# A change to a kernel

A Trainium2 kernel in Tile. Each change is traced through the code before it is run; then its result is given, and at the end why.

## The inputs

From the reference program:

~~~python
D_MODEL = 2048
BATCH = 1
SEQ = 256
DEPTH = 1
PLE_DIM = 256
N_HEADS = 16
HEAD_DIM = 128
D_ATTN = N_HEADS * HEAD_DIM
D_RNN = ((4 * D_MODEL // 3 + 255) // 256) * 256
N_RNN_BLOCKS = 16
RNN_BLOCK = D_RNN // N_RNN_BLOCKS
CONV_WIDTH = 4
LRU_C = 8.0
D_FF = ((8 * D_MODEL + 3 * 256 - 1) // (3 * 256)) * 256
Q_BLOCK = 128
EPS = 1e-6
IN_WIDTHS = (D_RNN, D_RNN, D_ATTN, D_ATTN, D_ATTN, D_MODEL, D_MODEL)
D_IN = sum(IN_WIDTHS)
IN_SPLIT_POINTS = tuple(int(v) for v in np.cumsum(IN_WIDTHS)[:-1])
DEPTH_2 = 2
D_MIX = D_MODEL
A_HEADS = 4
A_HEAD_DIM = 128
A_QK_HALF = A_HEAD_DIM // 2
D_A = A_HEADS * A_HEAD_DIM
B_HEADS = 8
B_HEAD_DIM = 128
D_B = B_HEADS * B_HEAD_DIM
DILATED_PATTERNS = ((128, 1), (512, 4), (2048, 16))
D_C = D_MIX - D_A - D_B
CONV_WIDTH_2 = 31
BLOCK = 128
N_BUCKETS = 32
MAX_DISTANCE = 2048
N_ATTN_HEADS = A_HEADS + B_HEADS
ALPHA = (2 * DEPTH_2) ** 0.25
BETA = (8 * DEPTH_2) ** -0.25
EPS_2 = 1e-5
D_IN_2 = sum(IN_SIZES)
def setup_inputs(seed=0):
    out = dict(first_inputs(seed))
    for name, value in second_inputs(seed + 1).items():
        if name != "x":
            out[name + "_2"] = value
    return out
def setup_inputs(seed=0):
    import zlib
    import numpy as np
    out = dict(_drawn_inputs(seed))
    spreads = {}
    factors = {'g_mix': 5.259,
     'b_rg_a': 8.0,
     'b_rg_x': 8.0,
     'q_gain': 8.0,
     'k_gain': 8.0,
     'g_ffn': 4.262,
     'g_ple': 27.907,
     'diff_lambda_2': 6.755,
     'diff_head_gain_2': 43.367,
     'conv_b_2': 8.0,
     'conv_ln_g_2': 41.856,
     'conv_ln_b_2': 38.124}
    for name, (base, spread) in spreads.items():
        noise = np.random.default_rng([zlib.crc32(name.encode()), seed]).standard_normal(out[name].shape)
        drawn = base * np.exp(spread * noise) if base else spread * noise
        out[name] = __import__('jax').numpy.asarray(drawn.astype(out[name].dtype))
    for name, factor in factors.items():
        out[name] = (out[name] * factor).astype(out[name].dtype)
    return out
~~~

## The kernel

This version passes the check below. Parts that the changes do not touch are left out, as marked.

~~~python
import math
from collections import deque
from contextlib import ExitStack
import numpy as np
import concourse.bass as bass
from concourse import mybir
from concourse._compat import with_exitstack
F32 = mybir.dt.float32
F32R = mybir.dt.float32r
AF = mybir.ActivationFunctionType
OP = mybir.AluOpType
AX = mybir.AxisListType
T = 256
D = 2048
KD = D // 128
D_RNN = 2816
KR = D_RNN // 128
RNN_BLOCK = 176
H1 = 16
D_FF = 5632
KF = D_FF // 128
EPS = 1e-6
EPS_2 = 1e-5
LRU_C = 8.0
DEPTH_2 = 2
A_H, B_H = 4, 8
TAPS = 31
ALPHA = (2 * DEPTH_2) ** 0.25
N_BUCKETS = 32
MAX_DISTANCE = 2048
NEG = -1e30
G = 8
LA = 3
N_CHUNKS = 7852
NT = -(-N_CHUNKS // G)
COL_XR, COL_GR, COL_Q, COL_K, COL_V, COL_GA, COL_GB = 0, 22, 44, 60, 76, 92, 108
C2_AQ, C2_AK, C2_AV, C2_AG = 0, 4, 8, 12
C2_BQ, C2_BK, C2_BV, C2_BG = 16, 24, 32, 40
C2_CU, C2_CGLU, C2_CG = 48, 52, 56
VW = 512
VEC = {}
def _vec_layout():
    at = 0
    for name, n in (
        ("g_mix", KD), ("conv_w", 4 * KR), ("conv_b", KR), ("b_rg_a", KR), ("b_rg_x", KR),
        ("lru_lambda", KR), ("q_gain", 1), ("k_gain", 1), ("g_ffn", KD), ("g_ple", KD),
        ("head_gain0", 1), ("head_gain1", 1), ("dw0", 4 * TAPS), ("dw1", 4 * TAPS),
        ("cb0", 4), ("cb1", 4), ("clg0", 4), ("clg1", 4), ("clb0", 4), ("clb1", 4),
        ("ln0", 2 * KD), ("ln1", 2 * KD), ("lam0", 256), ("lam1", 256),
    ):
        VEC[name] = (at, n)
        at += n
    return at
NV = _vec_layout()
def rg_span(m):
    lo = (m * 128) // RNN_BLOCK * RNN_BLOCK
    hi = min(((m * 128 + 127) // RNN_BLOCK + 1) * RNN_BLOCK, D_RNN)
    return range(lo // 128, (hi - 1) // 128 + 1)
@with_exitstack
def hybrid_kernel(ctx, tc, wst, xin, pin, vec, cst, relb, onehot, out, order):
    nc = tc.nc
    V, S, PE = nc.vector, nc.scalar, nc.tensor
    fix = ctx.enter_context(tc.tile_pool(name="fix", bufs=1))
    pool = ctx.enter_context(tc.tile_pool(name="pool", bufs=1))
    wp = ctx.enter_context(tc.tile_pool(name="wp", bufs=1))
    ps = ctx.enter_context(tc.tile_pool(name="ps", bufs=1, space=bass.MemoryType.PSUM))
    dram = ctx.enter_context(tc.tile_pool(name="dram", bufs=1, space=bass.MemoryType.DRAM))
    ctx.enter_context(tc.manual_schedule(engines={mybir.EngineType.PE}))
    SETS = {AF.Ln: "natural_log_exp_and_others", AF.Exp: "natural_log_exp_and_others",
            AF.Sigmoid: "sigmoid_and_others", AF.Tanh: "sigmoid_and_others",
            AF.Silu: "silu_and_others", AF.Sqrt: "sqrt_and_others",
            AF.Gelu_apprx_tanh: "gelu_apprx_tanh_and_others"}
    epoch = {"set": None, "ins": []}
    after = mybir.DependencyInfo(mybir.DependencyClass.NoSync, mybir.DependencyReason.DATA)
    def act(o, i, func, **kw):
        if func not in SETS:
            return S.activation(o, i, func, **kw)
        if SETS[func] != epoch["set"]:
            p = S.preload_act_table_set(SETS[func]).ins
            for q in epoch["ins"]:
                tc.add_manual_dep(p, q.name, after, reason="table order")
            epoch["set"], epoch["ins"] = SETS[func], [p]
        r = S.activation(o, i, func, **kw)
        tc.add_manual_dep(r.ins, epoch["ins"][0].name, after, reason="table order")
        epoch["ins"].append(r.ins)
        return r
    uid = [0]
    def nm(s):
        uid[0] += 1
        return f"{s}_{uid[0]}"
    def ct(dt=F32, cols=256):
        return pool.tile([128, cols], dt, name=nm("c"), tag="c", bufs=107)
    def wt(cols=384):
        return pool.tile([128, cols], F32, name=nm("w"), tag="w", bufs=11)
    def st(cols=2):
        return pool.tile([128, cols], F32, name=nm("s"), tag="s", bufs=24)
    def pm(cols=256):
        return ps.tile([128, cols], F32, name=nm("pm"), tag="mm", bufs=4)
    def pa(cols=512):
        return ps.tile([128, cols], F32, name=nm("pa"), tag="at", bufs=2)
    def pst(cols=512):
        return ps.tile([128, cols], F32, name=nm("pst"), tag="st", bufs=2)
    x = fix.tile([128, KD, T], F32, name="x")
    sv = fix.tile([128, NV], F32, name="sv")
    cs = fix.tile([128, 640], F32, name="cs")
    gm = fix.tile([128, KD], F32, name="gm")
# ... lines 107 to 110 left out
    onesD = fix.tile([128, 128], F32, name="onesD")
    ones5 = fix.tile([128, 128], F32, name="ones5")
    ones1 = fix.tile([128, 128], F32, name="ones1")
    negones = fix.tile([128, 128], F32, name="negones")
    e6 = fix.tile([128, 1], F32, name="e6")
    e5 = fix.tile([128, 1], F32, name="e5")
    one = fix.tile([128, 1], F32, name="one")
# ... lines 118 to 121 left out
    def vcol(name, j=0):
        at, n = VEC[name]
        assert j < n
        return sv[:, at + j:at + j + 1]
    hi_t, lo_t = {}, {}
    state = {"prep": LA + 1}
    def prep(t):
        raw = wp.tile([128, G * 128], F32, name=nm("raw"), tag="raw", bufs=LA + 2)
        nc.sync.dma_start(raw, wst[t])
        h = wp.tile([128, G * 128], F32R, name=nm("whi"), tag="whi", bufs=LA + 1)
        lo = wp.tile([128, G * 128], F32R, name=nm("wlo"), tag="wlo", bufs=LA + 1)
        n = 2 if t == 0 else 1
        for j in range(n):
            s = slice(j * G * 128 // n, (j + 1) * G * 128 // n)
            with tc.high_priority():
                act(h[:, s], raw[:, s], AF.Copy)
                V.tensor_tensor(lo[:, s], raw[:, s], h[:, s].bitcast(F32), op=OP.subtract)
        hi_t[t], lo_t[t] = h, lo
    def wnext(key, kr, mc, n=1):
        i = len(order)
        t, c = divmod(i, G)
        assert c + n <= G
        while state["prep"] <= min(t + LA, NT - 1):
            prep(state["prep"])
            state["prep"] += 1
        for j in range(n):
            order.append((key, kr, mc + j))
        for old in [o for o in hi_t if o < t]:
            del hi_t[old], lo_t[old]
        s = slice(c * 128, (c + n) * 128)
        return hi_t[t][:, s], lo_t[t][:, s]
    def mm3(o, w, a, first, last):
        wh, wl = w
        ah, al = a
        PE.matmul(o, wh, ah, start=first, stop=False)
        PE.matmul(o, wh, al, start=False, stop=False)
        PE.matmul(o, wl, ah, start=False, stop=last)
    sides = deque()
    def nothing():
        pass
    def side(n=1):
        for _ in range(n):
            if sides:
                sides.popleft()()
    def flush():
        while sides:
            sides.popleft()()
    def proj(key, mc, ops, krs=None, cols=256):
        o = pm(cols)
        krs = list(krs if krs is not None else range(len(ops)))
        for j, (kr, a) in enumerate(zip(krs, ops)):
            mm3(o, wnext(key, kr, mc), a, j == 0, j == len(ops) - 1)
        return o
    def proj4(keys, ops, cols=256, hooks={}):
        os = [pm(cols) for _ in keys]
        for kr, a in enumerate(ops):
            if kr in hooks:
                hooks[kr]()
            for o, (key, mc) in zip(os, keys):
                mm3(o, wnext(key, kr, mc), a, kr == 0, kr == len(ops) - 1)
        return os
    def vproj(key, mc, ops, scale_cols, sides_between=True):
        os = [pm(512) for _ in range(2)]
        for kr, (ah, al) in enumerate(ops):
            wh, wl = wnext(key, kr, mc, 4)
            first, last = kr == 0, kr == len(ops) - 1
            for b, o in enumerate(os):
                tb = slice(b * 128, (b + 1) * 128)
                PE.matmul(o, ah[:, tb], wh, start=first, stop=False)
                PE.matmul(o, ah[:, tb], wl, start=False, stop=False)
                PE.matmul(o, al[:, tb], wh, start=False, stop=last)
            if sides_between and kr % 4 == 3:
                side()
        v = []
        for b, o in enumerate(os):
            row = []
            for j in range(2):
                t = ct()
                src = o[:, j * 256:(j + 1) * 256]
                if scale_cols is None:
                    act(t, src, AF.Copy)
                else:
                    act(t, src, AF.Copy, scale=scale_cols[:, b:b + 1])
                row += [t[:, 0:128], t[:, 128:256]]
            v.append(row)
        return v
    def split(src):
        h, lo = ct(F32R), ct(F32R)
        act(h, src, AF.Copy)
        V.tensor_tensor(lo, src, h.bitcast(F32), op=OP.subtract)
        return h, lo
    def split_g(src, gcol):
        h, lo = ct(F32R), ct(F32R)
        act(h, src, AF.Copy, scale=gcol)
        V.scalar_tensor_tensor(lo, src, gcol, h.bitcast(F32), op0=OP.mult, op1=OP.subtract)
        return h, lo
    def rsqrt(ms, eps, mk):
        y0, s = mk(), mk()
        act(y0, ms, AF.Ln, bias=eps_t[eps])
        act(y0, y0, AF.Exp, scale=-0.5)
        epoch["ins"].append(act(s, y0, AF.Square).ins)
        V.scalar_tensor_tensor(s, ms, eps, s, op0=OP.add, op1=OP.mult)
        V.tensor_scalar(s, s, -0.5, 1.5, op0=OP.mult, op1=OP.add)
        V.tensor_tensor(y0, y0, s, op=OP.mult)
        return y0
    def add_sq(acc, src, first, E=V):
        if first:
            return act(acc, src, AF.Square)
        t = ct()
        r = act(t, src, AF.Square)
        E.tensor_tensor(acc, acc, t, op=OP.add)
        return r
    def rms_scale(acc):
        p = pst()
        PE.matmul(p[:, :256], onesD, acc, start=True, stop=True)
        return rsqrt(p[:, :256], EPS, ct)
    for t in range(KD // 2):
        if t <= LA:
            prep(t)
        nc.sync.dma_start(x[:, 2 * t:2 * t + 2], xin[:, 2 * t:2 * t + 2])
    ops, acc = [], ct()
    for k in range(KD):
        h, lo = ct(F32R), ct(F32R)
        V.tensor_scalar(h, x[:, k], gm[:, k:k + 1], None, op0=OP.mult)
        behind = V.scalar_tensor_tensor(lo, x[:, k], gm[:, k:k + 1], h.bitcast(F32), op0=OP.mult, op1=OP.subtract)
        ops.append((h, lo))
        with tc.high_priority():
            behind_s = add_sq(acc, x[:, k], k == 0, nc.gpsimd)
    rr = {}
    def late_loads():
        nc.sync.dma_start(sv, vec)
        nc.sync.dma_start(cs, cst[:, :640])
    def token_scale():
        rr["R"] = rms_scale(acc)
        pc = pst()
        for b in range(2):
            PE.matmul(pc[:, 2 * b:2 * b + 2], acc[:, b * 128:(b + 1) * 128], onesD[:, 0:2], start=True, stop=True)
        rr["Rc"] = rsqrt(pc[:, 0:4:2], EPS, st)
    first4 = proj4([("w_in", COL_XR), ("w_in", COL_GR), ("w_in", COL_XR + 1), ("w_in", COL_GR + 1)], ops,
                   hooks={3: late_loads, 13: token_scale})
    R, Rc = rr["R"], rr["Rc"]
    sp = pool.tile([128, KR], F32, name="sp")
    cneg = pool.tile([128, KR], F32, name="cneg")
    cpos = pool.tile([128, KR], F32, name="cpos")
# ... lines 266 to 270 left out
    qscale = pool.tile([128, 1], F32, name="qscale")
# ... lines 272 to 276 left out
    V.tensor_tensor(sp, sp, cpos, op=OP.add)
    V.tensor_scalar(cneg, sp, -LRU_C, None, op0=OP.mult)
    V.tensor_scalar(cpos, sp, LRU_C, None, op0=OP.mult)
    nlams, gcols = [], []
    for layer in range(DEPTH_2):
        lam_init = 0.8 - 0.6 * math.exp(-0.3 * layer)
        nlam, gcol = fix.tile([128, 1], F32, name=f"nlam{layer}"), fix.tile([128, 1], F32, name=f"gcol{layer}")
# ... lines 284 to 289 left out
        V.tensor_tensor(nlam, ls[:, 1:2], ls[:, 0:1], op=OP.subtract)
        V.tensor_scalar(nlam, nlam, -lam_init, None, op0=OP.add)
        V.tensor_scalar(gcol, vcol(f"head_gain{layer}"), 1.0 - lam_init, None, op0=OP.mult)
        nlams.append(nlam)
        gcols.append(gcol)
    stack.close()
    xc, xcs, gr, rt, it, yr = {}, {}, {}, {}, {}, {}
    def xr_job(m):
        o = first4[2 * m] if m < 2 else proj("w_in", COL_XR + m, ops)
        pad = wt(259)
        V.memset(pad[:, 0:3], 0.0)
        with tc.high_priority():
            V.tensor_tensor(pad[:, 3:259], o, R, op=OP.mult)
        c = ct()
        V.tensor_scalar(c, pad[:, 0:256], vcol("conv_w", m), vcol("conv_b", m), op0=OP.mult, op1=OP.add)
        for k in range(1, 4):
            V.scalar_tensor_tensor(c, pad[:, k:k + 256], vcol("conv_w", k * KR + m), c, op0=OP.mult, op1=OP.add)
        xc[m], xcs[m] = c, split(c)
    def gr_job(m):
        o = first4[2 * m + 1] if m < 2 else proj("w_in", COL_GR + m, ops)
        gr[m] = ct()
        with tc.high_priority():
            V.tensor_tensor(gr[m], o, R, op=OP.mult)
    def rg_job(m):
        span = rg_span(m)
        for key, d, b in (("rg_a", rt, "b_rg_a"), ("rg_x", it, "b_rg_x")):
            o = proj(key, m, [xcs[k] for k in span], span)
            d[m] = ct()
            with tc.high_priority():
                act(d[m], o, AF.Copy)
        for k in [k for k in xcs if all(k not in rg_span(mm) for mm in range(m + 1, KR))]:
            del xcs[k]
    at = {}
    def lru(ms):
        tt = {}
        def sig(ms):
            for m in ms:
                act(rt[m], rt[m], AF.Sigmoid, bias=vcol("b_rg_a", m))
                act(it[m], it[m], AF.Sigmoid, bias=vcol("b_rg_x", m))
        def tanh():
            for m in ms:
                tt[m] = ct()
                act(tt[m], rt[m], AF.Tanh, scale=cpos[:, m:m + 1])
                V.tensor_tensor(it[m], it[m], xc.pop(m), op=OP.mult)
        def decay():
            for m in ms:
                act(rt[m], rt[m], AF.Exp, scale=cneg[:, m:m + 1])
                s = ct()
                act(s, rt[m], AF.Square)
                V.scalar_tensor_tensor(tt[m], s, 1.0, tt[m], op0=OP.add, op1=OP.mult)
        def gelu():
            for m in ms:
                act(gr[m], gr[m], AF.Gelu_apprx_tanh)
        def root():
            for m in ms:
                act(tt[m], tt[m], AF.Sqrt)
                V.tensor_tensor(it[m], it[m], tt[m], op=OP.mult)
        def scan(ms):
            for m in ms:
                V.tensor_tensor_scan(tt[m], rt[m], it[m], initial=0.0, op0=OP.mult, op1=OP.add)
                V.tensor_tensor(gr[m], gr[m], tt[m], op=OP.mult)
                yr[m] = split(gr[m])
                del gr[m], rt[m], it[m], tt[m]
        h = (len(ms) + 1) // 2
        sides.extend([lambda: sig(ms[:h]), lambda: sig(ms[h:]), tanh, decay, gelu, root,
                      lambda: scan(ms[:h]), lambda: scan(ms[h:])])
    ready, batch = 0, []
    for m in range(KR):
# ... lines 358 to 361 left out
        while ready < KR and rg_span(ready)[-1] <= m - (m < KR - 1):
            rg_job(ready)
            side()
            batch.append(ready)
            ready += 1
            if len(batch) == 4 or ready == KR:
                lru(tuple(batch))
                batch = []
    assert ready == KR
    gates = {}
    def gate_job(m, col):
        o = proj("w_in", col + m, ops)
        t = ct()
        with tc.high_priority():
            V.tensor_tensor(t, o, R, op=OP.mult)
        gates[m] = t
    for m in range(KD):
        gate_job(m, COL_GA)
        side()
    flush()
    for m in range(KD):
        act(gates[m], gates[m], AF.Sigmoid)
    yrl = [yr.pop(m) for m in range(KR)]
    for m in range(KD):
        o = proj("w_rnn_out", m, yrl)
        V.tensor_tensor(gates[m], o, gates[m], op=OP.mult)
    mixr = dict(gates)
    gates.clear()
    del yrl
    def head_norm(src, gcol):
        s = ct()
        act(s, src, AF.Square)
        p = pst()
        PE.matmul(p[:, :256], ones1, s, start=True, stop=True)
        return p
    def head_job(col, gcol):
        o = proj("w_in", col, ops)
        q = ct()
        with tc.high_priority():
            V.tensor_tensor(q, o, R, op=OP.mult)
        s = ct()
        act(s, q, AF.Square)
        def fin():
            p = pst()
            PE.matmul(p[:, :256], ones1, s, start=True, stop=True)
            r = rsqrt(p[:, :256], EPS, ct)
            V.scalar_tensor_tensor(q, q, gcol, r, op0=OP.mult, op1=OP.mult)
        return q, fin
    yo = {}
    def stick_stages(h, q, k, v0, v1):
        d = {}
        def s1():
            p = pa()
            PE.matmul(p[:, 0:256], k[:, 0:128], q, start=True, stop=True)
            PE.matmul(p[:, 256:384], k[:, 128:256], q[:, 128:256], start=True, stop=True)
            z, t = wt(), wt()
            V.tensor_tensor(z, p[:, :384], maskneg, op=OP.add)
            act(t, z, AF.Abs)
            act(t, t, AF.Exp, scale=-1.0)
            act(t, t, AF.Ln, bias=one)
            V.scalar_tensor_tensor(t, z, 0.0, t, op0=OP.max, op1=OP.add)
            d["z"], d["t"] = z, t
        def s2():
            p = pa()
            t, z = d["t"], d["z"]
            PE.matmul(p[:, 0:256], negtri, t[:, 0:256], start=True, stop=False)
            PE.matmul(p[:, 128:256], negones, t[:, 256:384], start=False, stop=True)
            PE.matmul(p[:, 256:384], negtri, t[:, 256:384], start=True, stop=True)
            V.tensor_tensor(z, p[:, :384], z, op=OP.add)
            act(z, z, AF.Exp)
        def s3():
            p = pa()
            w = d["z"]
            PE.matmul(p[:, 0:256], v0, w[:, 0:256], start=True, stop=False)
            PE.matmul(p[:, 128:256], v1, w[:, 256:384], start=False, stop=True)
            yo[h] = split(p[:, 0:256])
            d.clear()
        return s1, s2, s3
    def interleave(stages):
        n = len(stages)
        k = len(stages[0])
        def step(i):
            for j in range(k - 1, -1, -1):
                if 0 <= i - 2 * j < n:
                    stages[i - 2 * j][j]()
        return [lambda i=i: step(i) for i in range(n + 2 * (k - 1))]
    for g in range(4):
        qs, ks = [], []
        late = []
        for lst, col, gc in ((qs, COL_Q, qscale), (ks, COL_K, vcol("k_gain"))):
            for j in range(4):
                q, fin = head_job(col + 4 * g + j, gc)
                lst.append(q)
                side()
                late.append(fin)
                if len(late) > 1:
                    late.pop(0)()
        v = vproj("w_in", COL_V + 4 * g, ops, Rc)
        late.pop(0)()
        flush()
        sides.extend(interleave([stick_stages(4 * g + j, qs[j], ks[j], v[0][j], v[1][j]) for j in range(4)]))
    del qs, ks, v, q, fin
    for m in range(KD):
        gate_job(m, COL_GB)
        side()
    flush()
    for m in range(KD):
        act(gates[m], gates[m], AF.Sigmoid)
    del ops
    yol = [yo.pop(h) for h in range(H1)]
    mix = []
    for m in range(KD):
        o = proj("w_attn_out", m, yol)
        V.tensor_tensor(gates[m], o, gates[m], op=OP.mult)
        V.tensor_tensor(gates[m], gates[m], mixr[m], op=OP.add)
        mix.append(split(gates[m]))
    gates.clear()
    mixr.clear()
    del yol
    ops = []
    acc = ct()
    for m in range(KD):
        o = proj("w_o", m, mix)
        V.tensor_tensor(x[:, m], o, x[:, m], op=OP.add)
        ops.append(split_g(x[:, m], vcol("g_ffn", m)))
        add_sq(acc, x[:, m], m == 0)
    del mix
    R = None
    bias = {}
    scratch = dram.tile([A_H + B_H, 128, 384], F32, name="scratch")
    rel_sb = pool.tile([N_BUCKETS, A_H + B_H], F32, name="rel_sb")
    nc.gpsimd.dma_start(rel_sb, relb)
    bt = {}
    def bias_load():
        oh = pool.tile([N_BUCKETS, 384], F32, name="oh", tag="w", bufs=11)
        nc.gpsimd.dma_start(oh, onehot)
        la, lb = wt(), wt()
        nc.gpsimd.dma_start(la, cst[:, 640:1024])
        nc.gpsimd.dma_start(lb, cst[:, 1024:1408])
        bt.update(oh=oh, la=la, lb=lb)
    def bias_rows(h):
        bt[h] = pool.tile([N_BUCKETS, 128], F32, name=nm("rb"), tag="c", bufs=107)
        V.tensor_copy(bt[h], rel_sb[:, h:h + 1].to_broadcast([N_BUCKETS, 128]))
    def bias_head(h):
        p = pa()
        PE.matmul(p[:, :384], bt.pop(h), bt["oh"], start=True, stop=True)
        r = wt()
        V.tensor_tensor(r, p[:, :384], bt["la" if h < A_H else "lb"], op=OP.add)
        nc.gpsimd.dma_start(scratch[h], r)
        bias[h] = ct()
        sc = scratch[h]
        nc.gpsimd.dma_start(bias[h], bass.AP(tensor=sc.tensor, offset=sc.offset + 127, ap=[[383, 128], [1, 256]]))
    sides.append(bias_load)
    sides.append(lambda: bias_rows(0))
    for h in range(A_H + B_H):
        sides.append(lambda h=h: (bias_rows(h + 1) if h + 1 < A_H + B_H else None, bias_head(h)))
    half = KF // 2
    for hf in range(2):
        hid = []
        for f in range(half):
            m = hf * half + f
            og = proj("w_ffn_gu", m, ops)
            ou = proj("w_ffn_gu", KF + m, ops) if R is None else None
            R = R if ou is None else rms_scale(acc)
            s = ct()
# ... lines 527 to 530 left out
            V.tensor_tensor(s, ou, s, op=OP.mult)
            hid.append(split(s))
        if hf:
            ops2, acc = [], ct()
            del ops
            psplit = []
            for k in range(2):
                t = ct()
                nc.gpsimd.dma_start(t, pin[:, k])
                psplit.append(split(t))
        for m in range(KD):
            o = proj("w_ffn_down", m, hid, range(hf * half, (hf + 1) * half))
            t = ct()
            V.tensor_tensor(t, o, R, op=OP.mult)
            V.tensor_tensor(x[:, m], x[:, m], t, op=OP.add)
            if hf:
                ops2.append(split_g(x[:, m], vcol("g_ple", m)))
                add_sq(acc, x[:, m], m == 0)
        del hid
    flush()
    bt.clear()
    ops = ops2
    del ops2
    pp = []
    for m in range(KD):
        o = proj("w_ple_proj", m, psplit)
        t = ct()
        act(t, o, AF.Copy)
        pp.append(t)
    R = rms_scale(acc)
    nops = []
    for m in range(KD):
        o = proj("w_ple_gate", m, ops)
        t = ct()
        V.tensor_tensor(t, o, R, op=OP.mult)
        act(t, t, AF.Sigmoid)
        V.tensor_tensor(t, t, pp[m], op=OP.mult)
        V.tensor_tensor(x[:, m], x[:, m], t, op=OP.add)
        nops.append(split(x[:, m]))
    ops = nops
    del nops, pp, psplit
    def softmax(p, h, scale):
        s = wt()
        b = bias[h]
        V.scalar_tensor_tensor(s[:, 0:256], p[:, 0:256], scale, b, op0=OP.mult, op1=OP.add)
        V.scalar_tensor_tensor(s[:, 256:384], p[:, 256:384], scale, b[:, 128:256], op0=OP.mult, op1=OP.add)
        mx, l = st(), st()
        V.reduce_max(mx[:, 0:1], s[:, 0:256], axis=AX.X)
        V.reduce_max(mx[:, 1:2], s[:, 256:384], axis=AX.X)
        V.tensor_scalar(mx, mx, -1.0, None, op0=OP.mult)
        act(s[:, 0:256], s[:, 0:256], AF.Exp, bias=mx[:, 0:1], accum_out=l[:, 0:1])
        act(s[:, 256:384], s[:, 256:384], AF.Exp, bias=mx[:, 1:2], accum_out=l[:, 1:2])
        V.reciprocal(l, l)
        return s, l
    def scale_rows(s, l):
        V.tensor_scalar(s[:, 0:256], s[:, 0:256], l[:, 0:1], None, op0=OP.mult)
        V.tensor_scalar(s[:, 256:384], s[:, 256:384], l[:, 1:2], None, op0=OP.mult)
    def scores(q, k, lo, hi):
        p = pa()
        PE.matmul(p[:, 0:256], q[lo:hi, 128:256], k[lo:hi, :], start=True, stop=True)
        PE.matmul(p[:, 256:384], q[lo:hi, 0:128], k[lo:hi, 0:128], start=True, stop=True)
        return p
    def transposed(s):
        p = pa()
        PE.transpose(p[:, 0:128], s[:, 256:384], ident)
        PE.transpose(p[:, 128:256], s[:, 0:128], ident)
        PE.transpose(p[:, 256:384], s[:, 128:256], ident)
        w = wt()
        act(w, p[:, :384], AF.Copy)
        return w
    def weighted(w, v0, v1):
        p = pa()
        PE.matmul(p[:, 0:256], v0, w[:, 0:256], start=True, stop=False)
        PE.matmul(p[:, 128:256], v1, w[:, 256:384], start=False, stop=True)
        return p[:, 0:256]
    def dil_stages(h, q, k, v0, v1, res):
        d = {}
        def s1():
            d["s"], l = softmax(scores(q, k, 0, 128), A_H + h, 128.0 ** -0.5)
            scale_rows(d["s"], l)
        def s2():
            d["w"] = transposed(d.pop("s"))
        def s3():
            o = weighted(d.pop("w"), v0, v1)
            t = ct()
            V.tensor_copy(t, o)
            res[h] = t
        return s1, s2, s3
    def diff_stages(h, q, k, v0, v1, nlam, gcol, res):
        d = {}
        def s1():
            d["a"], l = softmax(scores(q, k, 0, 64), h, 64.0 ** -0.5)
            scale_rows(d["a"], l)
        def s1b():
            s, l = softmax(scores(q, k, 64, 128), h, 64.0 ** -0.5)
            a = d["a"]
            V.tensor_tensor(l, l, nlam.to_broadcast([128, 2]), op=OP.mult)
            V.scalar_tensor_tensor(a[:, 0:256], s[:, 0:256], l[:, 0:1], a[:, 0:256], op0=OP.mult, op1=OP.add)
            V.scalar_tensor_tensor(a[:, 256:384], s[:, 256:384], l[:, 1:2], a[:, 256:384], op0=OP.mult, op1=OP.add)
        def s2():
            d["w"] = transposed(d.pop("a"))
        def s3():
            o = weighted(d.pop("w"), v0, v1)
            t, s = ct(), ct()
            act(t, o, AF.Copy)
            act(s, o, AF.Square)
            d["t"], d["s"] = t, s
        def s4():
            t = d.pop("t")
            p = pst()
            PE.matmul(p[:, :256], ones1, d.pop("s"), start=True, stop=True)
            r = rsqrt(p[:, :256], EPS_2, ct)
            V.scalar_tensor_tensor(t, t, gcol, r, op0=OP.mult, op1=OP.mult)
            res[h] = t
        return s1, s1b, s2, s3, s4
    for layer in range(DEPTH_2):
        W = f"w_in_2_{layer}"
# ... lines 648 to 650 left out
        dq = deque()
        def folded(o):
            wgb = st()
            t = ct()
            with tc.high_priority():
                V.tensor_copy(wgb, o[:, 256:258])
                V.tensor_scalar(wgb[:, 0:1], wgb[:, 0:1], -1.0, None, op0=OP.mult)
                V.scalar_tensor_tensor(t, ln["mean"], wgb[:, 0:1], o[:, 0:256], op0=OP.mult, op1=OP.add)
            V.tensor_tensor(t, t, ln["r"], op=OP.mult)
            return t, wgb[:, 1:2]
        def glu(c, u, g):
            s = ct()
            act(s, g[0], AF.Sigmoid, **({} if g[1] is None else {"bias": g[1]}))
            pad = wt(286)
            V.memset(pad[:, 0:30], 0.0)
            if u[1] is None:
                V.tensor_tensor(pad[:, 30:286], u[0], s, op=OP.mult)
            else:
                V.scalar_tensor_tensor(pad[:, 30:286], u[0], u[1], s, op0=OP.add, op1=OP.mult)
            hp.append(pad)
            a = ct()
            cacc.append(a)
            def tap(k):
                wcol = vcol(f"dw{layer}", 4 * k + c)
                if k == 0:
                    V.tensor_scalar(a, pad[:, 0:256], wcol, vcol(f"cb{layer}", c), op0=OP.mult, op1=OP.add)
                else:
                    V.scalar_tensor_tensor(a, pad[:, k:k + 256], wcol, a, op0=OP.mult, op1=OP.add)
            for k in range(TAPS):
                dq.append(lambda k=k: tap(k))
        def bg(n):
            for _ in range(n):
                if dq:
                    dq.popleft()()
        if layer:
            o4 = proj4([(W, C2_CU), (W, C2_CGLU), (W, C2_CU + 1), (W, C2_CGLU + 1)], dgs, 258, {2: stats})
            o4 = [folded(o) for o in o4]
            ops = []
            for c in range(4):
                if c > 1:
                    o4 += [folded(proj(W, col + c, dgs, cols=258)) for col in (C2_CU, C2_CGLU)]
                glu(c, o4[2 * c], o4[2 * c + 1])
                for m in range(4 * c, 4 * c + 4):
                    normed(m, nc.gpsimd if m % 2 else V)
                    ops.append(split(x[:, m]))
            del dgs, o4
        else:
            for c in range(4):
                glu(c, (proj(W, C2_CU + c, ops), None), (proj(W, C2_CGLU + c, ops), None))
        def plain(col):
            o = proj(W, col, ops)
            t = ct()
            with tc.high_priority():
                act(t, o, AF.Copy)
            return t
        aq, ak = [], []
        for lst, col in ((aq, C2_AQ), (ak, C2_AK)):
            for j in range(A_H):
                lst.append(plain(col + j))
                bg(4)
        av = vproj(W, C2_AV, ops, None)
        bg(16)
        res_a, res_b = {}, {}
        sides.extend(interleave([diff_stages(h, aq[h], ak[h], av[0][h], av[1][h], nlam, gcol, res_a) for h in range(A_H)]))
        del aq, ak, av
        cn = {}
        def conv_sum():
            s = ct()
            V.tensor_tensor(s, cacc[0], cacc[1], op=OP.add)
            V.tensor_tensor(s, s, cacc[2], op=OP.add)
            V.tensor_tensor(s, s, cacc[3], op=OP.add)
            cn["s"] = s
        def conv_center():
            p = pst()
            PE.matmul(p[:, :256], ones5, cn.pop("s"), start=True, stop=True)
            for c in range(4):
                V.tensor_tensor(cacc[c], cacc[c], p[:, :256], op=OP.subtract)
            q = ct()
            for c in range(4):
                add_sq(q, cacc[c], c == 0)
            cn["q"] = q
        def conv_norm():
            p = pst()
            PE.matmul(p[:, :256], ones5, cn.pop("q"), start=True, stop=True)
            r = rsqrt(p[:, :256], EPS_2, ct)
            for c in range(4):
                V.tensor_tensor(cacc[c], cacc[c], r, op=OP.mult)
        for g in range(2):
            bq, bk = [], []
            for lst, col in ((bq, C2_BQ), (bk, C2_BK)):
                for j in range(4):
                    lst.append(plain(col + 4 * g + j))
                    bg(5 if g == 0 else 4)
                    side()
            bv = vproj(W, C2_BV + 4 * g, ops, None)
            bg(16)
            assert not sides
            seq = interleave([dil_stages(4 * g + j, bq[j], bk[j], bv[0][j], bv[1][j], res_b) for j in range(4)])
            if g == 1:
                assert not dq
                hp.clear()
                conv_sum()
                seq.insert(3, conv_center)
                seq.insert(6, conv_norm)
            sides.extend(seq)
            del bq, bk, bv
        pre = {}
        for c in range(4):
            for name, col in (("cg", C2_CG), ("ag", C2_AG), ("bg", C2_BG)):
                pre[name, c] = plain(col + c)
                side()
        assert not sides
        flush()
        yops, sc = [], []
        def gated(key, kr, value):
            t = pre.pop(key)
            act(t, t, AF.Silu)
            V.tensor_tensor(t, value, t, op=OP.mult)
            yops.append((kr, split(t)))
        for h in range(4, B_H):
            o = proj(W, C2_BG + h, ops)
            if h == 4:
                for c in range(4):
                    act(cacc[c], cacc[c], AF.Silu, bias=vcol(f"clb{layer}", c), scale=vcol(f"clg{layer}", c))
                    sc.append(split(cacc[c]))
                late = []
            t = ct()
            act(t, o, AF.Silu)
            V.tensor_tensor(t, res_b.pop(h), t, op=OP.mult)
            late.append((4 + h, split(t)))
            gated(("ag", h - 4), h - 4, res_a.pop(h - 4))
            gated(("bg", h - 4), h, res_b.pop(h - 4))
        for c in range(4):
            gated(("cg", c), 12 + c, proj(f"conv_pw_2_{layer}", c, sc))
        yops += late
        del sc, late, t
        cacc.clear()
        del ops
        last = layer == DEPTH_2 - 1
        lnat = VEC[f"ln{layer}"][0]
        accd, accq = ct(), ct()
        shift = ct()
        krs = [kr for kr, _ in yops]
        yo2 = [a for _, a in yops]
        dgs = []
        def centred(m):
            if m == 0:
                V.tensor_copy(accd, x[:, 0])
                act(accq, x[:, 0], AF.Square)
            elif m < KD - 1:
                V.tensor_tensor(accd, accd, x[:, m], op=OP.add)
                add_sq(accq, x[:, m], False)
            if not last:
                h, lo = ct(F32R, 258), ct(F32R, 258)
                gb = sv[:, lnat + 2 * m:lnat + 2 * m + 2]
                act(h[:, 0:256], x[:, m], AF.Copy, scale=gb[:, 0:1])
                V.tensor_copy(h[:, 256:258], gb)
                V.scalar_tensor_tensor(lo[:, 0:256], x[:, m], gb[:, 0:1], h[:, 0:256].bitcast(F32),
                                       op0=OP.mult, op1=OP.subtract)
                V.tensor_tensor(lo[:, 256:258], gb, h[:, 256:258].bitcast(F32), op=OP.subtract)
                dgs.append((h, lo))
        for m in range(KD):
            o = proj(f"w_out_2_{layer}", m, yo2, krs)
            if m == 0:
                V.scalar_tensor_tensor(x[:, 0], x[:, 0], ALPHA, o, op0=OP.mult, op1=OP.add)
                continue
            if m == 1:
                p = pst()
                PE.matmul(p[:, :256], ones1, x[:, 0], start=True, stop=True)
                act(shift, p[:, :256], AF.Copy)
                V.tensor_tensor(x[:, 0], x[:, 0], shift, op=OP.subtract)
                centred(0)
# ... lines 823 to 829 left out
        ln = {}
        def stats():
            pd, pq = pst(), pst()
            PE.matmul(pd[:, 0:256], onesD, accd, start=True, stop=False)
            PE.matmul(pq[:, 0:256], onesD, accq, start=True, stop=False)
            PE.matmul(pd[:, 0:256], onesD, x[:, KD - 1], start=False, stop=True)
            PE.matmul(pq[:, 0:256], onesD, sq, start=False, stop=True)
            var, mean = ct(), ct()
            act(var, pd[:, 0:256], AF.Square)
            act(mean, pd[:, 0:256], AF.Copy)
            V.tensor_tensor(var, pq[:, 0:256], var, op=OP.subtract)
            ln["mean"], ln["r"] = mean, rsqrt(var, EPS_2, ct)
        def normed(m, E=V, E2=V):
            E.tensor_tensor(x[:, m], x[:, m], ln["mean"], op=OP.subtract)
            E2.tensor_tensor(x[:, m], x[:, m], ln["r"], op=OP.mult)
            act(x[:, m], x[:, m], AF.Identity, bias=sv[:, lnat + 2 * m + 1:lnat + 2 * m + 2],
                scale=sv[:, lnat + 2 * m:lnat + 2 * m + 1])
        if last:
            stats()
            for m in range(KD):
                E = nc.gpsimd if m % 4 == 3 else V
# ... lines 851 to 853 left out
def _bucket(d):
    d = np.maximum(d, 0)
    exact = N_BUCKETS // 2
    df = np.maximum(d, 1).astype(np.float64)
    large = exact + (np.log(df / exact) / math.log(MAX_DISTANCE / exact) * (N_BUCKETS - exact)).astype(np.int64)
    return np.where(d < exact, d, np.minimum(large, N_BUCKETS - 1))
# ... lines 860 to 875 left out
    def put(name, z):
        at, n = VEC[name]
        v[:, at:at + n] = np.asarray(z).reshape(n, 128).T
# ... lines 879 to 887 left out
        at, n = VEC[f"lam{i}"]
# ... lines 889 to 897 left out
    for key, name in (("rg_a", "w_rg_a"), ("rg_x", "w_rg_x")):
# ... lines 899 to 904 left out
    for i, (key, kr, mc) in enumerate(order):
        w[i // G, :, i % G] = mats[key][kr * 128:(kr + 1) * 128, mc * 128:(mc + 1) * 128]
    return w.reshape(NT, 128, G * 128)
def kernel(**inputs):
# ... lines 909 to 913 left out
    def ein(name, shape):
        return nc.dram_tensor(name, shape, F32, kind="ExternalInput").ap()
# ... lines 916 to 918 left out
    out = nc.dram_tensor("out_dram", (128, KD, T), F32, kind="ExternalOutput").ap()
# ... lines 920 to 937 left out
~~~

## The check

Each version is built for the chip and then run in the instruction-level simulator with its race detector on. The run must end, and the outputs must be finite and agree with the reference within bounds. A version can fail by a data race, a semaphore race, a deadlock, NaN or inf, wrong values, a read of memory that it has not written, or a refusal by the build. The simulator fills memory that was never written with NaN and refuses most reads of bytes that still belong to an earlier tile. Tile gives a tile its slot at its first write; tiles of one tag take their slots in the order in which the code first writes them, while other ready work may be reordered; a deadlock over slots is found when the kernel is built. The race detector takes semaphore waits and drains, with what follows from them, as order. Queue order serves between TensorE's matmuls and transposes, except in the row-tile case below; on another engine it does not order a compute instruction's write after an earlier compute instruction's read, whatever the distance. It also counts as data races, when nothing orders them, two engines on one PSUM bank and 32-partition quadrant, reads included; two matmuls from different row tiles of one tiling mode into one bank and quadrant; and two Pool instructions in which different Q7 cores both read or both write the same 16 partitions, the cores being counted from each operand's start partition. A wait on an engine's compute instruction covers its earlier compute instructions. Most reads of SBUF or PSUM bytes last written under another tensor's name are refused, padding included.

## Change 1, to the kernel above

~~~diff
--- before.py
+++ after.py
@@ -33,6 +33,7 @@
 LA = 3
 N_CHUNKS = 7852
 NT = -(-N_CHUNKS // G)
+NC, NP = 38, 38
 COL_XR, COL_GR, COL_Q, COL_K, COL_V, COL_GA, COL_GB = 0, 22, 44, 60, 76, 92, 108
 C2_AQ, C2_AK, C2_AV, C2_AG = 0, 4, 8, 12
 C2_BQ, C2_BK, C2_BV, C2_BG = 16, 24, 32, 40
@@ -88,8 +89,13 @@
     def nm(s):
         uid[0] += 1
         return f"{s}_{uid[0]}"
-    def ct(dt=F32, cols=256):
-        return pool.tile([128, cols], dt, name=nm("c"), tag="c", bufs=107)
+    def ct(cols=256):
+        return pool.tile([128, cols], F32, name=nm("c"), tag="c", bufs=NC)
+    def pair():
+        return pool.tile([128, 516], F32R, name=nm("p"), tag="p", bufs=NP)
+    def pair_ct():
+        t = pool.tile([128, 516], F32, name=nm("p"), tag="p", bufs=NP)
+        return t[:, 0:256], t[:, 256:512]
     def wt(cols=384):
         return pool.tile([128, cols], F32, name=nm("w"), tag="w", bufs=11)
     def st(cols=2):
@@ -152,10 +158,18 @@
         return hi_t[t][:, s], lo_t[t][:, s]
     def mm3(o, w, a, first, last):
         wh, wl = w
-        ah, al = a
-        PE.matmul(o, wh, ah, start=first, stop=False)
-        PE.matmul(o, wh, al, start=False, stop=False)
-        PE.matmul(o, wl, ah, start=False, stop=last)
+        PE.matmul(o[:, 0:512], wh, a[:, 0:512], start=first, stop=False)
+        PE.matmul(o[:, 0:256], wl, a[:, 0:256], start=False, stop=last)
+    def mm3_gb(o, w, a, first, last):
+        wh, wl = w
+        PE.matmul(o, wh, a[:, 0:258], start=first, stop=False)
+        PE.matmul(o, wh, a[:, 258:516], start=False, stop=False)
+        PE.matmul(o, wl, a[:, 0:258], start=False, stop=last)
+    def total(o):
+        t = ct()
+        with tc.high_priority():
+            V.tensor_tensor(t, o[:, 0:256], o[:, 256:512], op=OP.add)
+        return t
     sides = deque()
     def nothing():
         pass
@@ -166,30 +180,30 @@
     def flush():
         while sides:
             sides.popleft()()
-    def proj(key, mc, ops, krs=None, cols=256):
-        o = pm(cols)
+    def proj(key, mc, ops, krs=None, gb=False):
+        o = pm(258 if gb else 512)
         krs = list(krs if krs is not None else range(len(ops)))
         for j, (kr, a) in enumerate(zip(krs, ops)):
-            mm3(o, wnext(key, kr, mc), a, j == 0, j == len(ops) - 1)
-        return o
-    def proj4(keys, ops, cols=256, hooks={}):
-        os = [pm(cols) for _ in keys]
+            (mm3_gb if gb else mm3)(o, wnext(key, kr, mc), a, j == 0, j == len(ops) - 1)
+        return o if gb else total(o)
+    def proj4(keys, ops, gb=False, hooks={}):
+        os = [pm(258 if gb else 512) for _ in keys]
         for kr, a in enumerate(ops):
             if kr in hooks:
                 hooks[kr]()
             for o, (key, mc) in zip(os, keys):
-                mm3(o, wnext(key, kr, mc), a, kr == 0, kr == len(ops) - 1)
-        return os
+                (mm3_gb if gb else mm3)(o, wnext(key, kr, mc), a, kr == 0, kr == len(ops) - 1)
+        return os if gb else [total(o) for o in os]
     def vproj(key, mc, ops, scale_cols, sides_between=True):
         os = [pm(512) for _ in range(2)]
-        for kr, (ah, al) in enumerate(ops):
+        for kr, a in enumerate(ops):
             wh, wl = wnext(key, kr, mc, 4)
             first, last = kr == 0, kr == len(ops) - 1
             for b, o in enumerate(os):
                 tb = slice(b * 128, (b + 1) * 128)
-                PE.matmul(o, ah[:, tb], wh, start=first, stop=False)
-                PE.matmul(o, ah[:, tb], wl, start=False, stop=False)
-                PE.matmul(o, al[:, tb], wh, start=False, stop=last)
+                PE.matmul(o, a[:, tb], wh, start=first, stop=False)
+                PE.matmul(o, a[:, tb], wl, start=False, stop=False)
+                PE.matmul(o, a[:, 256 + b * 128:384 + b * 128], wh, start=False, stop=last)
             if sides_between and kr % 4 == 3:
                 side()
         v = []
@@ -206,15 +220,17 @@
             v.append(row)
         return v
     def split(src):
-        h, lo = ct(F32R), ct(F32R)
+        a = pair()
+        h, lo = a[:, 0:256], a[:, 256:512]
         act(h, src, AF.Copy)
         V.tensor_tensor(lo, src, h.bitcast(F32), op=OP.subtract)
-        return h, lo
+        return a
     def split_g(src, gcol):
-        h, lo = ct(F32R), ct(F32R)
+        a = pair()
+        h, lo = a[:, 0:256], a[:, 256:512]
         act(h, src, AF.Copy, scale=gcol)
         V.scalar_tensor_tensor(lo, src, gcol, h.bitcast(F32), op0=OP.mult, op1=OP.subtract)
-        return h, lo
+        return a
     def rsqrt(ms, eps, mk):
         y0, s = mk(), mk()
         act(y0, ms, AF.Ln, bias=eps_t[eps])
@@ -241,10 +257,11 @@
         nc.sync.dma_start(x[:, 2 * t:2 * t + 2], xin[:, 2 * t:2 * t + 2])
     ops, acc = [], ct()
     for k in range(KD):
-        h, lo = ct(F32R), ct(F32R)
+        a = pair()
+        h, lo = a[:, 0:256], a[:, 256:512]
         V.tensor_scalar(h, x[:, k], gm[:, k:k + 1], None, op0=OP.mult)
         behind = V.scalar_tensor_tensor(lo, x[:, k], gm[:, k:k + 1], h.bitcast(F32), op0=OP.mult, op1=OP.subtract)
-        ops.append((h, lo))
+        ops.append(a)
         with tc.high_priority():
             behind_s = add_sq(acc, x[:, k], k == 0, nc.gpsimd)
     rr = {}
@@ -313,10 +330,7 @@
     def rg_job(m):
         span = rg_span(m)
         for key, d, b in (("rg_a", rt, "b_rg_a"), ("rg_x", it, "b_rg_x")):
-            o = proj(key, m, [xcs[k] for k in span], span)
-            d[m] = ct()
-            with tc.high_priority():
-                act(d[m], o, AF.Copy)
+            d[m] = proj(key, m, [xcs[k] for k in span], span)
         for k in [k for k in xcs if all(k not in rg_span(mm) for mm in range(m + 1, KR))]:
             del xcs[k]
     at = {}
@@ -500,7 +514,7 @@
         nc.gpsimd.dma_start(lb, cst[:, 1024:1408])
         bt.update(oh=oh, la=la, lb=lb)
     def bias_rows(h):
-        bt[h] = pool.tile([N_BUCKETS, 128], F32, name=nm("rb"), tag="c", bufs=107)
+        bt[h] = pool.tile([N_BUCKETS, 128], F32, name=nm("rb"), tag="c", bufs=NC)
         V.tensor_copy(bt[h], rel_sb[:, h:h + 1].to_broadcast([N_BUCKETS, 128]))
     def bias_head(h):
         p = pa()
@@ -553,10 +567,7 @@
     del ops2
     pp = []
     for m in range(KD):
-        o = proj("w_ple_proj", m, psplit)
-        t = ct()
-        act(t, o, AF.Copy)
-        pp.append(t)
+        pp.append(proj("w_ple_proj", m, psplit))
     R = rms_scale(acc)
     nops = []
     for m in range(KD):
@@ -683,12 +694,12 @@
                 if dq:
                     dq.popleft()()
         if layer:
-            o4 = proj4([(W, C2_CU), (W, C2_CGLU), (W, C2_CU + 1), (W, C2_CGLU + 1)], dgs, 258, {2: stats})
+            o4 = proj4([(W, C2_CU), (W, C2_CGLU), (W, C2_CU + 1), (W, C2_CGLU + 1)], dgs, True, {2: stats})
             o4 = [folded(o) for o in o4]
             ops = []
             for c in range(4):
                 if c > 1:
-                    o4 += [folded(proj(W, col + c, dgs, cols=258)) for col in (C2_CU, C2_CGLU)]
+                    o4 += [folded(proj(W, col + c, dgs, gb=True)) for col in (C2_CU, C2_CGLU)]
                 glu(c, o4[2 * c], o4[2 * c + 1])
                 for m in range(4 * c, 4 * c + 4):
                     normed(m, nc.gpsimd if m % 2 else V)
@@ -698,11 +709,7 @@
             for c in range(4):
                 glu(c, (proj(W, C2_CU + c, ops), None), (proj(W, C2_CGLU + c, ops), None))
         def plain(col):
-            o = proj(W, col, ops)
-            t = ct()
-            with tc.high_priority():
-                act(t, o, AF.Copy)
-            return t
+            return proj(W, col, ops)
         aq, ak = [], []
         for lst, col in ((aq, C2_AQ), (ak, C2_AK)):
             for j in range(A_H):
@@ -801,14 +808,15 @@
                 V.tensor_tensor(accd, accd, x[:, m], op=OP.add)
                 add_sq(accq, x[:, m], False)
             if not last:
-                h, lo = ct(F32R, 258), ct(F32R, 258)
+                a = pair()
+                h, lo = a[:, 0:258], a[:, 258:516]
                 gb = sv[:, lnat + 2 * m:lnat + 2 * m + 2]
                 act(h[:, 0:256], x[:, m], AF.Copy, scale=gb[:, 0:1])
                 V.tensor_copy(h[:, 256:258], gb)
                 V.scalar_tensor_tensor(lo[:, 0:256], x[:, m], gb[:, 0:1], h[:, 0:256].bitcast(F32),
                                        op0=OP.mult, op1=OP.subtract)
                 V.tensor_tensor(lo[:, 256:258], gb, h[:, 256:258].bitcast(F32), op=OP.subtract)
-                dgs.append((h, lo))
+                dgs.append(a)
         for m in range(KD):
             o = proj(f"w_out_2_{layer}", m, yo2, krs)
             if m == 0:
~~~

### Trace

1. Hunks, in order.
 - `NC, NP = 38, 38` adds slot counts.
 - `ct` loses its dtype and gets 38 slots. `pair` adds tag "p", `[128, 516]` F32R, 38 slots. `pair_ct` is never called in printed lines.
 - `mm3` becomes two matmuls over 512 and 256 columns of one bank. `mm3_gb` keeps three at 258. `total` adds the halves of `o` into a `ct` tile.
 - `proj` and `proj4` use `pm(512)` or `pm(258)` and return `total(o)`, or `o` when `gb`.
 - `vproj` slices `a` at `tb` and at `256 + b * 128`.
 - `split`, `split_g` and the first operand loop write a pair.
 - `rg_job`, the PLE projection and `plain` lose their ScalarE copies. `bias_rows` takes NC.
 - Layer 1 passes `gb=True`. `centred` writes halves 0:258 and 258:516.

2. Are the indices right? In `split`, hi is 0:256 and lo is 256:512. Matmul 1 yields wh·hi in 0:256 and wh·lo in 256:512; matmul 2 adds wl·hi to 0:256. Their sum is the old three products. In `vproj`, b=0 takes lo 256:384 and b=1 takes 384:512. For gb, 258:516 is lo with its two gb columns. Every column read is written first; 512:516 of an ordinary pair is never read. This closes.

3. Do the accumulation bits survive? The first matmul has `start=True` over all 512 columns, one 2 KiB bank. For kr ≥ 1 the bits of both halves are set, so both accumulate. The 256:512 half never receives `stop=True`. PSUM uses 4+2+2 = 8 banks, as before. This closes.

4. Can pair slots deadlock?
 - RNN: 16 `ops` + 22 `yr` = 38, and `xcs` is gone by the end. At m=21, `yr` for 0..15 plus about four `xcs` plus 16 `ops` give 36.
 - FFN second half: hid 22 + psplit 2 + ops2. After m=13 that is 38. The pair of m=14 must wait for a `hid` release, which comes with the matmuls of m=15. Those need only `hid`, weights and a PSUM slot, and the `total` of m=14 does not use tag "p". PE proceeds, so there is no cycle.
 - Gated part: at most ops 16 + sc 4 + yops 16 = 36.

5. Can tag "c" deadlock with 38 slots?
 - Attention group start: mixr 16, R 1, old q/k 8, old v 4, then about six for the new head: 35.
 - GB gates end: 16 + 16 + R, plus a total and a product: 35.
 - Layer 0, g=1 after `vproj`: bias 12, cacc 4, res_a 4, res_b 4, bq/bk 8, bv 4, conv sum 1 = 37; the first `plain` makes 38, then step 0 frees two.
 - After all twelve `plain` calls: bias 12 + cacc 4 + res_a 4 + res_b 8 + pre 12 = 40, above 38. What can release? `act(cacc[c], ..., AF.Silu)` and `split(cacc[c])` need no "c" slot and no later `pre` tile, and the sc pairs are next in tag "p". Four `cacc` slots come free: 36, and `o` and `t` for h=4 make 38. `t` is then split and res_b(4) freed, so the chain continues. No cycle appears.
 - RNN batches depend on lines 358 to 361, partly left out. With eight side jobs per batch, the count stays near 31 to 35.

6. Does the space fit? Previously "c" was 107 slots of 258 columns: 1032 B, 1056 B padded to 32, so 112,992 B. Now c is 38·1024 = 38,912 and p is 38·2080 (2064 padded) = 79,040, together 117,952 B: a growth of 4,960 B. This needs the full sum.

7. The other tiles per partition, in bytes:
 - x 16·256·4 = 16,384. sv has NV = 16+88+88+2+32+2+248+24+64+512 = 1076 columns, 4,304, padded 4,320. cs 2,560. gm 64. Four ones tiles 2,048. e6, e5, one 96. nlam and gcol, four at 32, are 128.
 - wp: raw 5·4096, whi 4·4096, wlo 4·4096 = 53,248.
 - w 11·1536 = 16,896. s 24·32 = 768. sp, cneg, cpos 288. qscale 32. rel_sb 64.
 - Sum: 96,896. Before: 96,896 + 112,992 = 209,888. After: 96,896 + 117,952 = 214,848.

8. The Trainium skill (SBUF) puts usable space at about 208 KiB, 224 less the 16 KiB descriptor scratch: 212,992 B. The old sum fits with about 3,000 B left. The new one is about 2,000 B over. Without padding the others are 96,040 and the tags 38,912 + 78,432, giving 213,384, still about 500 B over. Masks appear to be slices of `cs`, so the left-out lines can only add to this. The limit is stated as approximate, so the margin is narrow, but every way of counting exceeds it.

9. Is the new operand set of `total` legal? `V.tensor_tensor(t, o[:, 0:256], o[:, 256:512], op=OP.add)` takes both tensor inputs from PSUM, since `o` is a `ps` tile. The Trainium skill (PSUM) states that a VectorE instruction may take at most one tensor input from PSUM, and that given two, trn2 reads the second as zeros with no error. The passing kernel never does this: `V.tensor_tensor(pad[:, 3:259], o, R, ...)` pairs PSUM with SBUF, and `scalar_tensor_tensor(s, ms, eps, s, ...)` has one PSUM tensor input. Every `proj` without gb now ends in the forbidden form, beginning with `first4`. A build that checks operands refuses it. If it only executed, the wh·lo term would vanish and leave reduced-precision activations.

10. Remaining places. `rg_job` keeps raw products in SBUF; the Sigmoid with its bias works in place on `d[m]`, which is writable. `plain` hands SBUF tiles to PE, as before. `folded` still reads PSUM `o` at 256:258, from `mm3_gb`. `total` in `high_priority` depends on the last matmul, so its bank read is ordered. `behind_s` and the pair writes do not conflict. Copies out of `vproj` are unchanged. Nothing further is found.

11. Weighing: two faults stand, both fixed by the text and not by the schedule. The two-PSUM-input add occurs in every ordinary projection, and the SBUF total is over the stated room. Both are met while the kernel is built, ahead of any run. Should the builder accept both, lost low-order terms are the next risk, then a pass if the simulator adds both halves. The forecast is a refusal by the build.

Verdict before the run: the build refuses it (chance of passing: 14 in 100).

### Result

The version was refused by the build.

~~~text
AssertionError: tensor_tensor: in0 and in1 cannot both be in PSUM; an instruction reads at most one non-scalar input from PSUM (copy one to SBUF first)
  line 930, in kernel: hybrid_kernel(tc, *[aps[n] for n in shapes], out, order)
  line 277, in hybrid_kernel: first4 = proj4([("w_in", COL_XR), ("w_in", COL_GR), ("w_in", COL_XR + 1), ("w_in", COL_GR + 1)], ops,
  line 196, in proj4: return os if gb else [total(o) for o in os]
  line 171, in total: V.tensor_tensor(t, o[:, 0:256], o[:, 256:512], op=OP.add)
~~~

## Trying a fix

Step 9 found this fault: in `total`, in0 is `o[:, 0:256]` and in1 is `o[:, 256:512]`, both slices of one `ps` tile, and `first4` reaches it first. Copying one half into `t` supplies the SBUF input. Step 8's space excess stands separately; one `raw` slot less covers it.

~~~diff
--- before.py
+++ after.py
@@ -133,5 +133,5 @@
     state = {"prep": LA + 1}
     def prep(t):
-        raw = wp.tile([128, G * 128], F32, name=nm("raw"), tag="raw", bufs=LA + 2)
+        raw = wp.tile([128, G * 128], F32, name=nm("raw"), tag="raw", bufs=LA + 1)
         nc.sync.dma_start(raw, wst[t])
         h = wp.tile([128, G * 128], F32R, name=nm("whi"), tag="whi", bufs=LA + 1)
@@ -169,5 +169,6 @@
         t = ct()
         with tc.high_priority():
-            V.tensor_tensor(t, o[:, 0:256], o[:, 256:512], op=OP.add)
+            act(t, o[:, 256:512], AF.Copy)
+            V.tensor_tensor(t, o[:, 0:256], t, op=OP.add)
         return t
     sides = deque()
~~~

The add now takes one PSUM input and the SBUF tile `t`, with no extra tag "c" slot. Dropping one `raw` slot takes 4,096 B from 214,848 B, leaving 210,752 B, below the limit of about 208 KiB. A `raw` slot is released by its own two splits, so four slots form no cycle. The risk left is a deadlock over the 38 "c" or 38 "p" slots, whose peaks reach the limit. A pass is somewhat more likely than not. Chance of passing: 60 in 100.

The patched version passed the check.

The run confirms that the two edits together pass the check; it was not on a chip. It does not show that the `raw` edit was needed. The patch cures the two-input fault and keeps the wide matmuls. It gives up one `raw` buffer of load lookahead and adds a ScalarE copy to each `total`. "Its own two splits" is false for `raw` of t = 0, which has four instructions.

## Why change 1 failed

The rule that decides the case is the limit of one non-scalar PSUM input per VectorE instruction. It stands in the build's message and on the Trainium skill's PSUM page. Before the change all three products accumulated in the same columns, so no add of two halves was needed.

On a chip. The build refuses this version, so no program exists and nothing reaches a chip.

The trace in hindsight. The forecast was right. Step 9 decided it.

Step 5 has a false count: "16 + 16 + R, plus a total and a product: 35". The product is itself the sixteenth gate, so that tally gives 34. Its RNN figure rested on left-out lines.

The sums of steps 6 to 8 recount correctly, with 214,848 B padded. The assertion came first, so the space fault named beside it was never met in a run. By the same sum the patched version takes 210,752 B, which is about 2,100 B under the limit of about 208 KiB, so its pass does not tell whether the larger total would have been refused. The finding of steps 4 and 5 that 38 and 38 slots do not deadlock held for the patched version, which keeps both counts and was built; that run does not check the single tallies.

To carry over. When a change puts partial products into separate column ranges of a PSUM tile and adds them afterwards, check that the VectorE instruction which adds them takes at most one tensor input from PSUM. The other half can first be copied to SBUF, or the products can be accumulated in the same columns so that no such add is needed.
